# A change to a kernel

A Trainium2 kernel in raw Bass. Each change is traced through the code before it is run; then its result is given, and at the end why.

## The inputs

From the reference program:

~~~python
D_MODEL = 2048
BATCH = 1
SEQ = 256
DEPTH = 1
EPS = 1e-6
SSD_WIDTH = D_MODEL // 2
SSD_HEAD_DIM = 64
SSD_HEADS = SSD_WIDTH // SSD_HEAD_DIM
SSD_GROUPS = 2
SSD_STATE = 128
SSD_CONV = 4
SSD_CHUNK = 128
ATT_WIDTH = D_MODEL - SSD_WIDTH
ATT_HEAD_DIM = 128
ATT_HEADS = ATT_WIDTH // ATT_HEAD_DIM
ATT_KV_HEADS = 4
IDX_HEADS = 16
IDX_HEAD_DIM = 64
IDX_TOPK_MAX = 256
Q_BLOCK = 128
D_FF = 4 * D_MODEL
MIX_WIDTH = SSD_WIDTH + ATT_WIDTH
DT_COL_SCALE = 0.1
N_Z = SSD_WIDTH
N_BC = SSD_GROUPS * SSD_STATE
CONV_CH = SSD_WIDTH + 2 * N_BC
N_DT = SSD_HEADS
N_Q = ATT_HEADS * ATT_HEAD_DIM
N_KV = ATT_KV_HEADS * ATT_HEAD_DIM
N_QI = IDX_HEADS * IDX_HEAD_DIM
N_KI = IDX_HEAD_DIM
N_WI = IDX_HEADS
IN_SIZES = (N_Z, CONV_CH, N_DT, N_Q, N_KV, N_KV, N_QI, N_KI, N_WI)
IN_WIDTH = N_Z + CONV_CH + N_DT + N_Q + 2 * N_KV + N_QI + N_KI + N_WI
N_MIXERS = 4
FOX_HEADS = 16
FOX_HEAD_DIM = D_MODEL // FOX_HEADS
LRU_WIDTH = 2688
LRU_BLOCKS = 16
CONV_WIDTH = 4
LRU_C = 8.0
def setup_inputs(seed=0):
    out = dict(first_inputs(seed))
    for name, value in second_inputs(seed + 1).items():
        if name != "x":
            out[name + "_2"] = value
    return out
def setup_inputs(seed=0):
    import zlib
    import numpy as np
    out = dict(_drawn_inputs(seed))
    spreads = {}
    factors = {'conv_b': 6.945,
     'g_ssd': 12.521,
     'g_q': 8.0,
     'g_k': 8.0,
     'g_kidx': 4.6,
     'g_mlp': 3.274,
     'fox_b_f_2': 24.48,
     'norm_g_2': 8.0}
    for name, (base, spread) in spreads.items():
        noise = np.random.default_rng([zlib.crc32(name.encode()), seed]).standard_normal(out[name].shape)
        drawn = base * np.exp(spread * noise) if base else spread * noise
        out[name] = __import__('jax').numpy.asarray(drawn.astype(out[name].dtype))
    for name, factor in factors.items():
        out[name] = (out[name] * factor).astype(out[name].dtype)
    return out
~~~

## The kernel

This version passes the check below. Parts that the changes do not touch are left out, as marked.

~~~python
from contextlib import ExitStack
import concourse.bass as bass
from concourse import mybir
P = 128
TOK = 256
NT = TOK // P
D = 2048
KT = D // P
EPS = 1e-6
NEG = -1e30
SSD_W, HEADS_S, HD_S, GROUPS, STATE, TAPS = 1024, 16, 64, 2, 128, 4
HPG = HEADS_S // GROUPS
CONV_CH = SSD_W + 2 * GROUPS * STATE
HEADS_A, KV_A, HD = 8, 4, 128
HEADS_I, HD_I = 16, 64
# ... lines 16 to 27 left out
HEADS_F = 16
F = 4 * D
HALF = F // 2
UP = HALF // 512
DOWN = D // 512
# ... lines 33 to 37 left out
PAIR = 2 * 512
SLOTS = HALF // (2 * P)
UNITS = (2, 5, 8, 11, 14)
NU = len(UNITS)
# ... lines 42 to 49 left out
def hybrid_then_fox(nc, x, g_mix, w_in, conv_w, conv_b, dt_bias, a_log, d_skip, g_ssd, g_q, g_k,
# ... lines 51 to 53 left out
    with ctx:
        def sem(name):
            return ctx.enter_context(nc.semaphore(name))
# ... lines 57 to 65 left out
        arena = lined_up(nc.sbuf_base)
        def region(start, *layers):
            end = start
            for layer in layers:
                at = start
                for name, shape, dt in layer:
                    T[name] = nc.alloc_sbuf_tensor_at(name, shape, dt, offset=at)
                    size = 2 if dt == BF16 else 4
                    for n in shape[1:]:
                        size *= n
                    at += -(-size // 32) * 32
                end = max(end, at)
            assert end <= nc.sbuf_usable_end
            return end
        T = {}
        def combinations(start, at, n):
            low = region(start, [("CH" + at, [P, n, 4, P], F32R)])
            return region(low, [("CS" + at, [P, n, 4, P], F32)], [("CL" + at, [P, n, 4, P], F32R)])
        combinations(arena, "x", 4)
# ... lines 85 to 91 stand in the diff
        XH, XL = XHL[:, :, 0, :], XHL[:, :, 1, :]
        arena = lined_up(region(arena, [("raw", slots, F32)], [("wl", slots, F32R)]))
        raw, wl = T["raw"], T["wl"]
        at = region(arena, [("SM", [P, NT, W_SMALL], F32), ("VB", [P, 3 * HEADS_S + HD_I], F32),
                            ("PR", [PARAMS + 3 * KT, P], F32), ("PC", [P, PARAMS], F32),
# ... lines 97 to 101 left out
        at2 = region(at, [("E", [P, HEADS_S, P], F32)], [("GS", [P, SSD_W], F32)])
        at3 = region(at2, [("XC", [P, CONV_CH // P, TOK], F32)], [("PTm", [P, HEADS_A, 3 * P], F32)],
# ... lines 104 to 106 left out
        at = region(at3, [("RCm", [P, TOK], F32), ("SMT", [W_SMALL, TOK], F32)], [("XDD", [P, SSD_W], F32)],
                    [("ST", [P, GROUPS, 512], F32)])
        at = region(at, [("U", [P, CONV_CH // P, TAPS - 1 + TOK], F32)],
                    [("Q", [P, NT, HEADS_A * HD], F32), ("K", [P, NT, KV_A * HD], F32)],
                    [("Z", [P, NT, SSD_W], F32)])
        at = region(at, [("QI", [P, HEADS_I // 2, TOK], F32), ("R", [P, 2, 512], F32)],
                    [("QT", [P, HEADS_A, TOK], F32), ("KTt", [P, KV_A, TOK], F32)])
        at = region(at, [("KI2", [P, NT, 2 * HD_I], F32), ("KIT", [P, TOK], F32), ("SC", [P, 3 * P], F32),
                         ("WK", [P, TOK], F32), ("GT", [P, TOK], F32), ("EQ", [P, TOK], F32),
                         ("CS", [P, TOK], F32), ("M8", [P, 8], F32)],
                    [("Lm", [P, 4, 3 * P], F32), ("V", [P, NT, KV_A * HD], F32)])
        combinations(arena, "b", 4)
        at = region(arena, [("HB", [P, NT, D], F32)], [("FQ", [P, HEADS_F, TOK], F32)])
# ... lines 120 to 122 left out
        at = region(at, [("FK", [P, HEADS_F, TOK], F32)])
        low = region(at, [("NHf", [P, KT, HEADS_F], F32R)])
        region(low, [("NRf", [P, KT, HEADS_F], F32)], [("NLf", [P, KT, HEADS_F], F32R)])
        low = region(at, [("FV", [P, NT, D], F32), ("PTf", [P, HEADS_F, 3 * P], F32)])
        region(low, [("Lf", [P, 2, 3 * P], F32),
# ... lines 128 to 130 left out
                    ("FST", [P, 16], F32), ("RCf", [P, TOK], F32)],
# ... lines 132 to 134 left out
        GR = T["GR"]
        U, Q, K, Z, QI, R, QT, KTt, KI2, KIT = (T[n] for n in "U Q K Z QI R QT KTt KI2 KIT".split())
        SC, WK, GT, EQ, CS, M8, Lm, V = (T[n] for n in "SC WK GT EQ CS M8 Lm V".split())
# ... lines 138 to 145 stand in the diff
        bank = [ctx.enter_context(nc.psum_tensor(f"bank{i}", [P, 512], F32)) for i in range(8)]
        acc = [[bank[0], bank[1]], [bank[2], bank[3]]]
        side = bank[4:8]
        raw_landed = [sem(f"raw_landed{i}") for i in range(4)]
        hi_ready = sem("hi_ready")
        lo_ready = sem("lo_ready")
        chunk_used = sem("chunk_used")
        acc_freed = [[sem(f"acc_freed{p}{b}") for b in range(2)] for p in range(2)]
# ... lines 154 to 163 left out
        fb_landed = sem("fb_landed")
        sums_stored = sem("sums_stored")
        bias_landed = sem("bias_landed")
# ... lines 167 to 172 stand in the diff
        comb_low = sem("comb_low")
        mixed_right = sem("mixed_right")
        mixed_part = sem("mixed_part")
# ... lines 176 to 178 left out
        pair_part = sem("pair_part")
# ... lines 180 to 183 left out
        sum_ready = sem("sum_ready")
        ssq_ready = sem("ssq_ready")
# ... lines 186 to 189 left out
        piece_landed = [sem(f"piece_landed{k}") for k in range(KT)]
# ... lines 191 to 197 left out
        hl_ready = sem("hl_ready")
# ... lines 199 to 226 left out
        B_HALF = UP + 2 * DOWN
        def up_acc(half, n):
            return 2 * n - (1 if half == 0 and n else 0)
        O_DOWN = [up_acc(half, UP) for half in range(2)]
        O_HALF = O_DOWN[0] + DOWN
# ... lines 232 to 244 left out
        for b0 in (B_M1, B_M2):
            for half in range(2):
                first = b0 + half * B_HALF + (half == 0)
# ... lines 248 to 250 left out
        def slot(buffer, b, j):
            high, low = PHASES.get((b, j), PHASES.get(b, (0, 0)))
            at = j * SLOT + ASIDE * (high if buffer is wh else low)
            return buffer[:, at:at + 4 * 512].rearrange("p (k n) -> p k n", n=512)
# ... lines 255 to 289 left out
        for n in range(8):
            use(("xt", 0, n))
# ... lines 292 to 294 left out
        for m in (1, 2):
            for n in range(8):
                use(("xt", m, n))
        for n in sorted(FOX_AT):
            for u in FOX_AT[n]:
# ... lines 300 to 307 stand in the diff
        def after_slot(b, s):
            return 4 * b + s + 1
        def score_heads(g):
# ... lines 311 to 320 left out
        def wait_emptied(eng, name):
            b, n = uses[name]
            eng.wait_ge(side_free[b], n + 1)
# ... lines 324 to 338 left out
        def _(sp):
            def chunk(w, b, j, k0, col):
                if not (isinstance(b, int) and b == 0):
                    sp.wait_ge(chunk_used, 4 * b + j - 3)
                src = w[k0 * P:(k0 + 4) * P, col].rearrange("(k p) n -> p k n", p=P)
                sp.dma_start(slot(raw, b, j), src).then_inc(raw_landed[j], 16)
# ... lines 345 to 347 left out
            def half_panels(w, b, col):
                for j in range(4):
                    sp.wait_ge(chunk_used, 4 * b + j - 3)
                    c, r = col + 256 * (j // 2), 8 * P * (j % 2)
                    sp.dma_start(slot(raw, b, j).rearrange("p a (c n) -> p (a c) n", n=256),
                                 w[r:r + 8 * P, c:c + 256].rearrange("(k p) n -> p k n", p=P))\
                      .then_inc(raw_landed[j], 16)
            def narrow_weights(w, dst, col, width, n0):
                sp.dma_start(dst[:, :, n0:n0 + width], w[:, col:col + width].rearrange("(k p) n -> p k n", p=P))\
                  .then_inc(narrow_landed, 16)
            def mlp(w_a, w_b, b0, last_gain=None):
                for half in range(2):
                    b = b0 + half * B_HALF
                    if half == 0:
                        panel(w_a, b, 0, half * HALF)
# ... lines 363 to 386 stand in the diff
                                          .then_inc(g_landed, 16)
                                    if m == 1:
                                        if j == 0:
                                            sp.wait_ge(x_kept, 64)
                                        at = (slice(0, P), j // 2, slice(1024 * (j % 2), 1024 * (j % 2) + 1024))
                                        sp.dma_start(X[at], kept_x[at]).then_inc(x_back, 16)
            def x_part(i, c0, width):
                cols = slice(c0, c0 + width)
                sp.dma_start(X[:, :, cols], x[0].rearrange("(t p) n -> p t n", p=P)[:, :, cols])\
# ... lines 396 to 418 left out
            for n in range(DOWN):
                panel(fox_w_out[0], B_FOUT + n, 0, 512 * n)
                if n == 0:
                    sp.dma_start(G1[:, :], norm_g[0, 1].unsqueeze(0).broadcast_to([P, D])).then_inc(g1_landed, 16)
            mlp(mlp_w1[0], mlp_w2[0], B_M2, norm_g[0, 3])
            for t in range(NT):
                for q in range(4):
                    cols = slice(512 * q, 512 * q + 512)
                    sp.wait_ge(x_final, 4 * t + q + 1)
                    sp.dma_start(out[0, t * P:(t + 1) * P, cols], X[:, t, cols]).then_inc(out_stored, 16)
            sp.wait_ge(out_stored, 128)
# ... lines 430 to 434 left out
        def _(pool):
            def causal(t):
                pool.memset(t[:, :], 0.0).then_inc(pool_order, 1)
            def causal_select(t):
                for c in (0, 2 * P):
                    last = pool.affine_select(out=t[:, c:c + P], in_=t[:, c:c + P], compare_op=ALU.is_ge,
# ... lines 441 to 466 left out
            pool.wait_ge(chunk_used, 4 * B_FOX)
# ... lines 468 to 493 left out
        def _(act):
# ... lines 495 to 499 left out
            def hi(b, j):
                act.wait_ge(raw_landed[j], landed(b, j))
                act.activation(slot(wh, b, j), slot(raw, b, j), ACT.Copy).then_inc(hi_ready, 1)
            def std(name_in, n_in, name_out, dst, src):
                act.wait_ge(name_in, n_in)
                act.activation(dst, src, ACT.Sqrt).then_inc(name_out, 1)
            def take_quarter(m, q):
                if m == 1:
                    act.wait_ge(chunk_used, 4 * (B_WOUT + DOWN - 1) + q + 1)
                for n in (2 * q, 2 * q + 1):
                    take_pair(m, n)
            def take_pair(m, n):
                wait_full(act, ("xt", m, n))
                for i in range(2):
                    k = 2 * n + i
                    ins = act.activation(XH[:, k, :], side_bank(("xt", m, n))[:, i * TOK:(i + 1) * TOK], ACT.Copy,
                                         scale=gT[:, m * KT + k:m * KT + k + 1])
# ... lines 517 to 527 left out
            def square_sums(which, q, src):
                act.wait_ge(ssq_ready, 4 * which + q + 1)
                after(act.activation(junk[:, :], src[0], ACT.Square, accum_out=ssq[:, 0, q:q + 1]))
                act.activation(junk[:, :], src[1], ACT.Square, accum_out=ssq[:, 1, q:q + 1]).then_inc(ssq_ready, 1)
            def squares(which, q):
                if which == 2:
                    act.wait_ge(chunk_used, 4 * (B_FOUT + q) + 4)
                    square_sums(which, q, [acc[(O_FOUT + q) % 2][t][:, :] for t in range(NT)])
                else:
                    act.wait_ge(sum_ready, 4 * (which - which // 3) + q + 1)
                    src = HB if which == 4 else X
                    square_sums(which, q, [src[:, t, 512 * q:512 * q + 512] for t in range(NT)])
# ... lines 540 to 549 left out
            def take(kind, o, n, b):
                if kind in ("xbc", "fq", "fk"):
                    return
                act.wait_ge(chunk_used, 4 * b + 4)
# ... lines 554 to 557 left out
                src = acc[o % 2][1]
# ... lines 559 to 561 left out
                elif kind in ("k", "v"):
                    dst = {"k": K, "v": V}[kind][:, 1, :]
                elif kind in ("q", "z"):
# ... lines 565 to 567 left out
                if kind in ("k", "q", "z", "v", "fv"):
                    act.wait_ge(step["rs_ready"], 2 if kind == "fv" else 1)
                act.activation(dst, src[0:dst.shape[0], 0:dst.shape[1]], ACT.Copy, scale=rows_root)\
# ... lines 571 to 579 stand in the diff
                        act.activation(TH[:, :, :], TS[:, :, :], ACT.Copy).then_inc(mixed_high, 1)
                    else:
                        hi(b + s // 4, s % 4)
                def whole(u, o, b):
                    act.wait_ge(chunk_used, 4 * b + 4)
                    for k in range(2):
                        act.wait_ge(hl_ready, 2 * u + k + 1)
                        act.activation(RB[:, k, :], acc[o % 2][k][:, :], ACT.Relu).then_inc(acc_freed[o % 2][k], 1)
                def part(u, o, b, j):
                    act.wait_ge(chunk_used, 4 * b + j + 1)
                    for k in range(2):
                        act.wait_ge(hl_ready, 2 * u + k + 1)
                        act.activation(RB[:, k, TOK:], acc[o % 2][k][:, TOK:], ACT.Copy).then_inc(part_ready, 1)
# ... lines 593 to 599 left out
                def hidden(j, half, n, b):
                    if j >= 2:
                        if half == 0 and n == 0:
                            return
                        u, e, wide, tile = up_acc(half, n), 1, False, 4 * n
                    else:
                        n, b = n - 1, b - 1
                        if n < 0:
                            return
                        u, e, wide, tile = up_acc(half, n + 1) - 1, 3, half == 0 and n == 0, 4 * n + 2
                        if wide:
                            tile = 4 * n
# ... lines 612 to 621 stand in the diff
                    else:
                        part(u, o, b, e)
                for half in range(2):
                    b = b0 + half * B_HALF
                    for n in range(UP):
                        for j in range(4):
# ... lines 628 to 651 stand in the diff
                                squares(which, n - 1)
                            if half == 1 and which == 1 and j in ((5, 7) if n == 2 else (5,)):
                                take_quarter(2, (n - 2) * 2 + j // 2 - 2)
                    last = b + UP + 2 * DOWN
                    if half == 0:
                        hi(last, 0)
                        hi(last, 1)
            def piece(k):
                act.wait_ge(piece_landed[k], 16)
                h, w = (slot(z, B_WIN, k // 4)[:, k % 4, :] for z in (wh, raw))
                act.activation(h, w, ACT.Copy).then_inc(piece_high, 1)
            def first_squares(q):
# ... lines 664 to 670 left out
                if q == 3:
                    ins.then_inc(ssq_ready, 1)
# ... lines 673 to 691 left out
            def narrow_hi(m):
                h, came, l = narrow[m]
                act.wait_ge(narrow_landed, 48 if m else 32)
                act.activation(h[:, :, :], came[:, :, :], ACT.Copy).then_inc(narrow_high, 1)
# ... lines 696 to 700 left out
            def conv_start(i):
                wait_emptied(act, "params")
                o = O_WIN + 2 + i // 4
                for t in range(NT):
                    act.wait_ge(acc_freed[o % 2][t], o // 2 + 1)
# ... lines 706 to 716 left out
            def turned(n):
                wait_full(act, ("qkt", n))
                dst = QT[:, 2 * n:2 * n + 2, :] if n < 4 else KTt[:, 2 * n - 8:2 * n - 6, :]
                free(act.activation(dst.rearrange("p h t -> p (h t)"), side_bank(("qkt", n))[:, :], ACT.Copy,
                                    scale=PC[:, 60:61] if n < 4 else PC[:, 61:62]), ("qkt", n))
            def gate(g):
                for t in range(NT):
                    o = O_WIN + 8 + g
                    act.wait_ge(acc_freed[o % 2][t], o // 2 + 1)
# ... lines 726 to 936 left out
        def _(dve):
# ... lines 938 to 942 left out
            def lo(b, j):
                dve.wait_ge(hi_ready, split(b, j))
                dve.tensor_tensor(slot(wl, b, j), slot(raw, b, j), slot(wh, b, j).bitcast(F32), ALU.subtract)\
                   .then_inc(lo_ready, 1)
# ... lines 947 to 953 left out
            def mean_square(m, n_ssq):
                dve.wait_ge(ssq_ready, n_ssq)
                after(dve.tensor_reduce(rstd[:, m, :], ssq[:, :, :], AX, ALU.add))
                return dve.tensor_scalar(rstd[:, m, :], rstd[:, m, :], 1.0 / D, EPS, ALU.mult, ALU.add)
            def inverse_square(m, n_ssq):
                after(mean_square(m, n_ssq))
                after(dve.reciprocal(rstd[:, m, :], rstd[:, m, :]))
# ... lines 961 to 1003 left out
            def add_panel(o, b, q, dst, scale=None, first=False):
                dve.wait_ge(chunk_used, 4 * b + 4)
                cols = slice(512 * q, 512 * q + 512)
                for t in range(NT):
                    src = acc[o % 2][t][:, :]
# ... lines 1009 to 1015 left out
                    ins.then_inc(acc_freed[o % 2][t], 1)
            def take(kind, o, n, b):
                dve.wait_ge(chunk_used, 4 * b + 4)
                if kind == "z" and n == 0:
                    wait_full(dve, ("qkt", 5))
                src = acc[o % 2][0]
# ... lines 1022 to 1029 left out
                if kind in ("xbc", "fq", "fk"):
# ... lines 1031 to 1033 left out
                    for k in range(2):
                        f = slice(4 * n + 2 * k, 4 * n + 2 * k + 2)
                        dst = U[:, f, TAPS - 1:] if kind == "xbc" else {"fq": FQ, "fk": FK}[kind][:, f, :]
                        src = acc[o % 2][k][:, :].rearrange("p (f t) -> p f t", f=2)
                        dve.scalar_tensor_tensor(out=dst, in0=src, scalar=SCALE if kind == "fq" else 1.0,
                                                 in1=along[:, :].unsqueeze(1).broadcast_to([P, 2, TOK]),
                                                 op0=ALU.mult, op1=ALU.mult).then_inc(acc_freed[o % 2][k], 1)
                elif kind == "qi":
                    dve.tensor_copy(dst, src[:, :]).then_inc(acc_freed[o % 2][0], 1)
                else:
                    c = rstd[:, 2 if kind == "fv" else 0, 0:1]
                    dve.tensor_scalar(dst, src[:, 0:dst.shape[1]], c, None, ALU.mult)\
                       .then_inc(acc_freed[o % 2][0], 1)
# ... lines 1047 to 1074 left out
            def mlp(b0, o0, u0, dst, m):
                scale = rstd[:, m, :]
                def square(u, o, wide):
                    for k in range(2):
                        if wide:
                            dve.wait_ge(acc_freed[o % 2][k], o // 2 + 1)
                            dve.tensor_tensor(RB[:, k, :], RB[:, k, :], RB[:, k, :], ALU.mult).then_inc(sq_ready, 1)
                        else:
                            dve.wait_ge(hl_ready, 2 * u + k + 1)
                            dve.wait_ge(part_ready, 2 * (u - u // U_HALF[1] - (1 if u % U_HALF[1] else 0)) + k + 1)
                            dve.tensor_tensor(RB[:, k, 0:TOK], acc[o % 2][k][:, 0:TOK], RB[:, k, TOK:], ALU.add)\
                               .then_inc(acc_freed[o % 2][k], 1)
                    if not wide:
                        for k in range(2):
                            dve.wait_ge(acc_freed[o % 2][k], o // 2 + 1)
# ... lines 1090 to 1092 left out
                def low(u, tile, wide):
                    f = 2 if wide else 1
                    for k in range(2):
                        dve.wait_ge(hh_ready, 2 * u + k + 1)
                        at = slice(tile + f * k, tile + f * k + f)
                        dve.tensor_tensor(hl[:, at, :], RB[:, k, 0:f * TOK].rearrange("p (f t) -> p f t", f=f),
                                          hh[:, at, :].bitcast(F32), ALU.subtract).then_inc(hl_ready, 1)
                def hidden(j, half, n):
                    if j >= 2:
                        if half == 0 and n == 0:
                            return
                        u, wide, tile = up_acc(half, n), False, 4 * n
                    else:
                        n = n - 1
                        if n < 0:
                            return
# ... lines 1109 to 1129 stand in the diff
                    dve.wait_ge(comb_part, 2 * n + 1)
# ... lines 1131 to 1147 stand in the diff
                    dve.tensor_tensor(TS[:, 0, :], w[0], w[1], ALU.add).then_inc(mixed_part, 1)
                    dve.tensor_tensor(w[1], w[1], w[3], ALU.add).then_inc(mixed_right, 1)
                    dve.wait_ge(mixed_part, 2 * n + 1)
                    dve.tensor_tensor(TS[:, 1, :], TS[:, 0, :], w[3], ALU.add).then_inc(mixed_part, 1)
                    dve.wait_ge(mixed_part, 2 * n + 2)
                    dve.tensor_tensor(TS[:, 2, :], TS[:, 1, :], w[2], ALU.add).then_inc(mixed_sums, 1)
                    dve.wait_ge(mixed_sums, n + 1)
                    lo(b + s // 4, j)
# ... lines 1156 to 1186 stand in the diff
                    add(0, 0, side[0][:, :])
# ... lines 1188 to 1197 stand in the diff
                        for j in range(4):
# ... lines 1199 to 1220 stand in the diff
                                    summed(od + n - 1)
                            if half == 1 and j in ((5, 7) if n == 2 else (5,)):
                                q = (n - 2) * 2 + j // 2 - 2
                                if m == 1:
# ... lines 1225 to 1232 stand in the diff
                        lo(last, 1)
                        add_panel(od + DOWN - 1, last - 1, DOWN - 1, dst, scale, m == 3)
            def summed(o):
                for t in range(NT):
                    dve.wait_ge(acc_freed[o % 2][t], o // 2 + 1)
                dve.engine_nop().then_inc(sum_ready, 1)
# ... lines 1239 to 1271 left out
            def step_sizes():
                T = DTS
# ... lines 1274 to 1285 left out
            def score_add(g):
                t, per, hs = score_heads(g)
                wait_emptied(dve, ("score", g))
                for i in range(per):
                    h, width = hs[i], P * (t + 1)
                    src, w = R[:, g % 2, width * i:width * (i + 1)], SM[:, t, HD_I + h:HD_I + h + 1]
# ... lines 1292 to 1324 left out
            def head_squares(src, half, at, o):
                for t in range(NT):
                    dve.wait_ge(acc_freed[o % 2][t], o // 2 + 1)
# ... lines 1328 to 1357 left out
            def inputs(c):
                for half in range(2):
                    wait_full(dve, ("xst", 2 * c + half))
                    src = heads(side_bank(("xst", 2 * c + half))[:, :], HD_S)
# ... lines 1362 to 1480 left out
            def fox_logs():
                narrow_rows(2)
                dve.wait_ge(fb_landed, 16)
                T = FS
# ... lines 1485 to 1621 left out
            def last_gain(q):
# ... lines 1623 to 1658 left out
            for t in range(NT):
                if t == 0:
                    dve.wait_ge(first_tokens, 1)
                else:
                    dve.wait_ge(chunk_used, 4 * B_END)
# ... lines 1664 to 1666 left out
                dve.wait_ge(ssq_ready, 20)
# ... lines 1668 to 1678 left out
                for q in range(4):
                    cols = slice(512 * q, 512 * q + 512)
                    dve.scalar_tensor_tensor(out=X[:, t, cols], in0=HB[:, t, cols], scalar=mine,
                                             in1=X[:, t, cols], op0=ALU.mult, op1=ALU.add).then_inc(x_final, 1)
        @block.tensor
        def _(pe):
            def acc_wait(o, n=None):
                n = o // 2 if n is None else n
                if not (isinstance(n, int) and n == 0):
                    for t in range(2):
                        pe.wait_ge(acc_freed[o % 2][t], n)
# ... lines 1690 to 1701 left out
            def cols(b, j, o_par, first, last, k0):
# ... lines 1703 to 1705 left out
                mm.then_inc(chunk_used, 1)
            def half_cols(b, o):
                for j in range(4):
                    x, e = o + j // 2, j % 2
                    if e == 0:
                        acc_wait(x)
# ... lines 1712 to 1722 left out
                    mm.then_inc(chunk_used, 1)
# ... lines 1724 to 1739 left out
            def opening_panel():
# ... lines 1741 to 1745 left out
                for k in range(KT):
                    if k % 2:
                        wait_emptied(pe, ("xt", 0, k // 2))
# ... lines 1749 to 1752 left out
                    if k % 4 == 3:
                        mm.then_inc(chunk_used, 1)
                    if k == 0 or k % 2 and k < KT - 3:
                        turn_first(k // 2 + (2 if k else 1))
            def turn_quarter(m, q):
                pe.wait_ge(sum_ready, 4 * (m - 1) + q + 1)
                for n in (2 * q, 2 * q + 1):
                    turn_pair(m, n)
            def turn_pair(m, n):
                wait_free(pe, ("xt", m, n))
# ... lines 1763 to 1767 left out
            def first_panel(form, m, b, o, plan={}):
# ... lines 1769 to 1772 left out
                for j in range(4):
                    if j == 0:
                        acc_wait(o)
                    wait_emptied(pe, ("xt", m, 2 * j))
                    wait_emptied(pe, ("xt", m, 2 * j + 1))
# ... lines 1778 to 1783 left out
            def panel(form, b, o, plan={}, slot=0):
                acc_wait(o)
# ... lines 1786 to 1791 left out
            def three(bk, a, w, first=False, last=False):
                pe.matmul(bk[:, :], a[0], w[0], start=first, stop=False)
                pe.matmul(bk[:, :], a[0], w[1], start=False, stop=False)
                return pe.matmul(bk[:, :], a[1], w[0], start=False, stop=last)
            def eight(b, s):
                j = s % 4
                pe.wait_ge(lo_ready, split(b + s // 4, j))
                for k in range(2):
                    for t in range(NT):
                        a = [z[:, 2 * s + k, t * P:(t + 1) * P] for z in (hh, hl)]
                        for c in range(2):
# ... lines 1803 to 1812 stand in the diff
                a11, a12 = ([z[:, 2 * s + k, 0:P] for z in (hh, hl)] for k in range(2))
                a22 = [z[:, 2 * s + 1, P:2 * P] for z in (hh, hl)]
                p1, q6, q7, p5 = acc[o % 2][0], acc[o % 2][1], acc[(o + 1) % 2][0], acc[(o + 1) % 2][1]
                pe.wait_ge(lo_ready, split(b + s // 4, j))
                three(p1, a11, w11, first, last)
                three(side[0], a12, w21)
                pe.wait_ge(comb_low, n + 1)
                three(side[1], s4, w22)
                three(q7, s3, w_right, first, last)
                pe.wait_ge(mixed_low, n + 1)
                three(p5, s1, t1, first, last)
                three(q6, s2, t2, first, last)
                three(side[2], a22, t4).then_inc(chunk_used, 1)
# ... lines 1826 to 1853 stand in the diff
                            if half == 1 and m == 1 and j in ((3, 5) if n == 2 else (3,)):
                                turn_quarter(2, (n - 2) * 2 + j // 2 - 1)
                if m == 3:
# ... lines 1857 to 1873 left out
            def attn_values(a, h, PT):
                wait_emptied(pe, ("PT", a, h))
                o = fox_acc(8 + h // 4) if a else (O_WIN + 10)
                if not a or h % 4 == 0:
                    for t in range(NT):
                        pe.wait_ge(acc_freed[o % 2][t], o // 2 + 1)
# ... lines 1880 to 1898 left out
            def fill(name):
# ... lines 1900 to 1914 left out
                elif kind == "narrow_rows":
                    m = name[1]
                    src = FTT if m else SMT
# ... lines 1918 to 1978 left out
                elif kind == "qkt":
                    n = name[1]
                    pe.wait_ge(step["qk_normed"], 6 if n >= 4 else 4 if n >= 2 else 2)
                    src, h0 = (Q, 2 * n) if n < 4 else (K, 2 * n - 8)
# ... lines 1983 to 1987 left out
                elif kind == "S":
                    a, h = name[1:]
                    if a:
                        if h < 4:
                            for t in range(NT):
                                pe.wait_ge(acc_freed[O_FOX % 2][t], O_FOX // 2 + 1)
# ... lines 1994 to 2002 left out
                else:
                    pe.wait_ge(step["lf_ready"], 1)
                    pe.wait_ge(consts_ready, 4)
                    first, second = FS[:, 7, 0:HEADS_F], FS[:, 7, HEADS_F:]
# ... lines 2007 to 2069 left out
~~~

## The check

Each version is built for the chip and then run in the instruction-level simulator with its race detector on. The run must end, and the outputs must be finite and agree with the reference within bounds. A version can fail by a data race, a semaphore race, a deadlock, NaN or inf, wrong values, a read of memory that it has not written, or a refusal by the build. The simulator fills memory that was never written with NaN and refuses most reads of bytes that still belong to an earlier tile.

## Change 1, to the kernel above

~~~diff
--- before.py
+++ after.py
@@ -85,7 +85,7 @@
         arena = region(arena, [("X", [P, NT, D], F32)])
         low = region(arena, [("TH", [P, 3, 512], F32R)])
         region(region(low, [("TS", [P, 3, 512], F32)], [("TL", [P, 3, 512], F32R)]), [("G", [P, D], F32)])
-        arena = region(arena, [("XHL", [P, KT, 2, TOK], F32R)])
+        arena = region(arena, [("XHL", [P, KT, 2, TOK], F32R)], [("XK", [P, 6, 2, TOK], F32)])
         slots = [P, 3 * SLOT + 4 * 512 + (TURNS - 1) * ASIDE]
         arena = lined_up(region(arena, [("wh", slots, F32R)]))
         X, XHL, TH, TS, TL, wh = (T[n] for n in "X XHL TH TS TL wh".split())
@@ -138,8 +138,10 @@
         HB, FQ, hh, hl, RB, FK, G1, FV, PTf = (T[n] for n in "HB FQ hh hl RB FK G1 FV PTf".split())
         Lf, FS, FB, CT, BT, Uf, ONE = (T[n] for n in "Lf FS FB CT BT Uf ONE".split())
         kept_x = nc.dram_tensor("kept_x", (TOK, D), F32).ap().rearrange("(t p) n -> p t n", p=P)
+        kept_turned = nc.dram_tensor("kept_turned", (P, 6 * 2 * TOK), F32).ap()\
+            .rearrange("p (k s t) -> p k s t", k=6, s=2)
         sums = nc.dram_tensor("key_sums", (HEADS_F, TOK), F32).ap()
-        FST, G = T["FST"], T["G"]
+        FST, G, XK = T["FST"], T["G"], T["XK"]
         narrow = {0: (T["NHm"], T["NRm"], T["NLm"]), 2: (T["NHf"], T["NRf"], T["NLf"])}
         SMT, FTT = T["SMT"], T["FTT"]
         RCm, RCf = T["RCm"], T["RCf"]
@@ -167,6 +169,8 @@
         bias_ready = sem("bias_ready")
         x_kept = sem("x_kept")
         x_back = sem("x_back")
+        turned_kept = sem("turned_kept")
+        turned_back = sem("turned_back")
         comb_part = sem("comb_part")
         comb_sums = sem("comb_sums")
         comb_high = sem("comb_high")
@@ -300,8 +304,10 @@
                 use(u)
         for n in range(8):
             use(("xt", 3, n))
-        def unit(m, i):
-            return NU * (m // 3) + i
+        def pair_count(m, half):
+            return 2 * (m // 3) + half
+        def unit(m, half, i):
+            return NU * pair_count(m, half) + i
         def combos(m, i):
             at, n = ("g", 0) if i == 4 else (("b", "x")[m // 3], i)
             return (T[c + at][:, n, :, :] for c in ("CS", "CH", "CL"))
@@ -363,24 +369,33 @@
                     else:
                         half_panels(w_a, b, half * HALF)
                     for n in range(1, UP):
+                        if half == 0 and last_gain is not None and n < 3:
+                            sp.wait_ge(sum_ready, 12)
+                            for c in range(2):
+                                at = (slice(0, P), n - 1, slice(1024 * c, 1024 * c + 1024))
+                                sp.dma_start(kept_x[at], X[at]).then_inc(x_kept, 16)
                         half_panels(w_a, b + n, half * HALF + 512 * n)
-                        if half == 0 and last_gain is not None and n < 5:
-                            sp.wait_ge(sum_ready, 12)
-                            at = (slice(0, P), (n - 1) // 2, slice(1024 * ((n - 1) % 2), 1024 * ((n - 1) % 2) + 1024))
-                            sp.dma_start(kept_x[at], X[at]).then_inc(x_kept, 16)
-                    if half:
-                        for i in range(SLOTS):
-                            bi, j = b + UP + i // 4, i % 4
-                            sp.wait_ge(chunk_used, 4 * bi + j - 3)
-                            r = HALF + 2 * P * i
-                            sp.dma_start(slot(raw, bi, j).rearrange("p (k c) n -> p k (c n)", k=2),
-                                         w_b[r:r + 2 * P, 0:PAIR].rearrange("(k p) n -> p k n", p=P))\
-                              .then_inc(raw_landed[j], 16)
-                    for n in range(2 * half, DOWN):
+                        if half == 0 and n == 3:
+                            for i in range(3):
+                                wait_emptied(sp, ("xt", 1 if last_gain is None else 3, i))
+                            if last_gain is not None:
+                                sp.wait_ge(turned_back, 16)
+                            sp.dma_start(kept_turned, XK[:, :, :, :]).then_inc(turned_kept, 16)
+                    for i in range(SLOTS):
+                        bi, j = b + UP + i // 4, i % 4
+                        sp.wait_ge(chunk_used, 4 * bi + j - 3)
+                        r = half * HALF + 2 * P * i
+                        sp.dma_start(slot(raw, bi, j).rearrange("p (k c) n -> p k (c n)", k=2),
+                                     w_b[r:r + 2 * P, 0:PAIR].rearrange("(k p) n -> p k n", p=P))\
+                          .then_inc(raw_landed[j], 16)
+                    for n in range(2, DOWN):
                         for m in range(2):
                             for j in range(4):
                                 k0 = half * HT + 16 * m + 4 * j
                                 chunk(w_b, b + UP + 2 * n + m, j, k0, slice(512 * n, 512 * n + 512))
+                                if half == 0 and n == 2 and m == 0 and j == 3:
+                                    sp.wait_ge(turned_kept, 16 if last_gain is None else 32)
+                                    sp.dma_start(XK[:, :, :, :], kept_turned).then_inc(turned_back, 16)
                                 if half and last_gain is not None and n == 2:
                                     if m == 0 and j == 3:
                                         sp.dma_start(G[:, :], last_gain.unsqueeze(0).broadcast_to([P, D]))\
@@ -571,9 +586,9 @@
                    .then_inc(acc_freed[o % 2][1], 1)
             def mlp(b0, o0, u0, which):
                 m = 3 if which == 4 else 1
-                def pair_slot(b, s):
+                def pair_slot(b, s, half):
                     if s in UNITS:
-                        i = unit(m, UNITS.index(s))
+                        i = unit(m, half, UNITS.index(s))
                         act.wait_ge(mixed_right, i + 1)
                         hi(b + s // 4, s % 4)
                         act.wait_ge(mixed_sums, i + 1)
@@ -612,10 +627,10 @@
                     o, u = o0 + half * O_HALF + u, u0 + half * U_HALF[0] + u
                     if j % 2:
                         high(u, tile, wide)
-                        if half and tile // 2 in UNITS:
+                        if tile // 2 in UNITS:
                             i = UNITS.index(tile // 2)
                             cs, ch, cl = combos(m, i)
-                            act.wait_ge(comb_sums, unit(m, i) + 1)
+                            act.wait_ge(comb_sums, unit(m, half, i) + 1)
                             act.activation(ch, cs, ACT.Copy).then_inc(comb_high, 1)
                     elif wide:
                         whole(u, o, b)
@@ -628,24 +643,22 @@
                             if n or j >= (2 if half else 3):
                                 hi(b + n, j)
                             hidden(j, half, n, b + n)
-                    if half:
-                        od = o0 + O_HALF + O_DOWN[1]
-                        for s in range(SLOTS):
-                            pair_slot(b + UP, s)
-                            if s < 2:
-                                hidden(s, half, UP, b + UP)
-                        hi(b + UP + 4, 0)
-                        act.wait_ge(chunk_used, after_slot(b + UP, UNITS[-1]))
-                        act.activation(RB[:, 0, :], acc[od % 2][0][:, :], ACT.Copy)\
-                           .then_inc(acc_freed[od % 2][0], 1)
-                    for n in range(2 * half, DOWN):
+                            if which == 4 and half == 0 and n == 1 and j < 2:
+                                squares(3, 2 * j)
+                                squares(3, 2 * j + 1)
+                    od = o0 + half * O_HALF + O_DOWN[half]
+                    for s in range(SLOTS):
+                        pair_slot(b + UP, s, half)
+                        if s < 2:
+                            hidden(s, half, UP, b + UP)
+                    hi(b + UP + 4, 0)
+                    act.wait_ge(chunk_used, after_slot(b + UP, UNITS[-1]))
+                    act.activation(RB[:, 0, :], acc[od % 2][0][:, :], ACT.Copy)\
+                       .then_inc(acc_freed[od % 2][0], 1)
+                    for n in range(2, DOWN):
                         for j in range(8):
-                            if not half or n > 2 or j:
+                            if n > 2 or j:
                                 hi(b + UP + 2 * n + j // 4, j % 4)
-                            if n == 0 and j < 2:
-                                hidden(j, half, UP, b + UP)
-                            if which == 4 and half == 0 and n == 0 and 3 <= j < 7:
-                                squares(3, j - 3)
                             if half == 1 and j == 3:
                                 if n == 2:
                                     squares(which, 0)
@@ -1109,21 +1122,22 @@
                         u, wide = up_acc(half, n + 1) - 1, half == 0 and n == 0
                         tile = 4 * n if wide else 4 * n + 2
                     o, u = o0 + half * O_HALF + u, u0 + half * U_HALF[0] + u
-                    mixed = half and tile // 2 in UNITS
+                    mixed = tile // 2 in UNITS
                     if j % 2:
                         low(u, tile, wide)
                         if mixed:
-                            combos_low(UNITS.index(tile // 2))
+                            combos_low(half, UNITS.index(tile // 2))
                     else:
                         square(u, o, wide)
                         if mixed:
-                            combos_sums(UNITS.index(tile // 2), u)
-                def combos_sums(i, u):
+                            combos_sums(half, UNITS.index(tile // 2), u)
+                def combos_sums(half, i, u):
                     cs, ch, cl = combos(m, i)
                     a11, a21, a12, a22 = (RB[:, k, t * P:(t + 1) * P] for k in range(2) for t in range(2))
-                    n = unit(m, i)
+                    n = unit(m, half, i)
                     if m == 3:
                         dve.wait_ge(x_kept, 64)
+                        dve.wait_ge(ssq_ready, 17)
                     dve.wait_ge(sq_ready, 2 * u + 2)
                     dve.tensor_tensor(cs[:, 0, :], a22, a21, ALU.subtract).then_inc(comb_part, 1)
                     dve.tensor_tensor(cs[:, 2, :], a21, a11, ALU.subtract)
@@ -1131,17 +1145,19 @@
                     dve.tensor_tensor(cs[:, 1, :], a11, cs[:, 0, :], ALU.add).then_inc(comb_part, 1)
                     dve.wait_ge(comb_part, 2 * n + 2)
                     dve.tensor_tensor(cs[:, 3, :], a12, cs[:, 1, :], ALU.subtract).then_inc(comb_sums, 1)
-                def combos_low(i):
+                def combos_low(half, i):
                     cs, ch, cl = combos(m, i)
-                    dve.wait_ge(comb_high, unit(m, i) + 1)
+                    dve.wait_ge(comb_high, unit(m, half, i) + 1)
                     dve.tensor_tensor(cl, cs, ch.bitcast(F32), ALU.subtract).then_inc(comb_low, 1)
-                def pair_slot(b, s):
+                def pair_slot(b, s, half):
                     j = s % 4
                     if s not in UNITS:
                         lo(b + s // 4, j)
                         return
                     i = UNITS.index(s)
-                    n = unit(m, i)
+                    n = unit(m, half, i)
+                    if half == 0:
+                        dve.wait_ge(turned_kept, 16 * (1 + m // 3))
                     w = [slot(raw, b + s // 4, j)[:, q, :] for q in range(4)]
                     dve.wait_ge(raw_landed[j], landed(b + s // 4, j))
                     dve.wait_ge(chunk_used, after_slot(b, UNITS[i - 1]) if i else 4 * b)
@@ -1156,31 +1172,33 @@
                     dve.wait_ge(mixed_high, n + 1)
                     dve.tensor_tensor(TL[:, :, :], TS[:, :, :], TH[:, :, :].bitcast(F32), ALU.subtract)\
                        .then_inc(mixed_low, 1)
-                def add(t, c, src):
+                def add(t, c, src, first=False):
                     d = dst[:, t, 512 * c:512 * c + 512]
+                    if first:
+                        return dve.tensor_scalar(d, src, scale[:, t:t + 1], None, ALU.mult)
                     return dve.scalar_tensor_tensor(out=d, in0=src, scalar=scale[:, t:t + 1], in1=d,
                                                     op0=ALU.mult, op1=ALU.add)
-                def products(b, o):
+                def products(b, o, half):
                     r0, r1 = RB[:, 0, :], RB[:, 1, :]
                     q6, q7, p5 = acc[o % 2][1], acc[(o + 1) % 2][0], acc[(o + 1) % 2][1]
-                    c = 6 * (m // 3)
+                    c, first = 6 * pair_count(m, half), m == 3 and half == 0
                     dve.wait_ge(chunk_used, after_slot(b, UNITS[-1]))
                     dve.wait_ge(acc_freed[o % 2][0], o // 2 + 1)
                     dve.tensor_tensor(r1, q6[:, :], r0, ALU.subtract).then_inc(acc_freed[o % 2][1], 1)
-                    add(0, 0, r0).then_inc(pair_part, 1)
+                    add(0, 0, r0, first).then_inc(pair_part, 1)
                     dve.wait_ge(acc_freed[o % 2][1], o // 2 + 1)
                     dve.wait_ge(pair_part, c + 1)
                     dve.tensor_tensor(r0, r1, p5[:, :], ALU.subtract).then_inc(pair_part, 1)
                     dve.wait_ge(pair_part, c + 2)
-                    add(0, 1, r0).then_inc(pair_part, 1)
+                    add(0, 1, r0, first).then_inc(pair_part, 1)
                     dve.tensor_tensor(r1, r1, q7[:, :], ALU.add).then_inc(acc_freed[(o + 1) % 2][0], 1)
                     dve.wait_ge(acc_freed[(o + 1) % 2][0], (o + 1) // 2 + 1)
                     dve.wait_ge(pair_part, c + 3)
                     dve.tensor_tensor(r0, r1, p5[:, :], ALU.subtract).then_inc(acc_freed[(o + 1) % 2][1], 1)
                     dve.wait_ge(acc_freed[(o + 1) % 2][1], (o + 1) // 2 + 1)
-                    add(1, 1, r0).then_inc(pair_part, 1)
-                def direct(b):
-                    c = 6 * (m // 3)
+                    add(1, 1, r0, first).then_inc(pair_part, 1)
+                def direct(b, half):
+                    c, first = 6 * pair_count(m, half), m == 3 and half == 0
                     dve.wait_ge(chunk_used, 4 * (b + 4))
                     dve.wait_ge(pair_part, c + 4)
                     dve.tensor_tensor(RB[:, 0, :], side[2][:, :], RB[:, 1, :], ALU.subtract).then_inc(pair_part, 1)
@@ -1188,10 +1206,11 @@
                     add(0, 1, side[1][:, :])
                     add(1, 1, side[3][:, :])
                     dve.wait_ge(pair_part, c + 5)
-                    add(1, 0, RB[:, 0, :]).then_inc(pair_part, 1)
+                    add(1, 0, RB[:, 0, :], first).then_inc(pair_part, 1)
                     dve.wait_ge(pair_part, c + 6)
-                    for q in range(2):
-                        dve.engine_nop().then_inc(sum_ready, 1)
+                    if half:
+                        for q in range(2):
+                            dve.engine_nop().then_inc(sum_ready, 1)
                 for half in range(2):
                     b, od = b0 + half * B_HALF, o0 + half * O_HALF + O_DOWN[half]
                     for n in range(UP):
@@ -1199,22 +1218,21 @@
                             if n or j >= (2 if half else 3):
                                 lo(b + n, j)
                             hidden(j, half, n)
-                    if half:
-                        for s in range(SLOTS):
-                            pair_slot(b + UP, s)
-                            if s < 2:
-                                hidden(s, half, UP)
-                        lo(b + UP + 4, 0)
-                        products(b + UP, od)
-                    for n in range(2 * half, DOWN):
+                    for s in range(SLOTS):
+                        pair_slot(b + UP, s, half)
+                        if s < 2:
+                            hidden(s, half, UP)
+                        if half == 0 and m == 3 and s == 7:
+                            inverse_square(3, 17)
+                    lo(b + UP + 4, 0)
+                    products(b + UP, od, half)
+                    for n in range(2, DOWN):
                         for j in range(8):
-                            if not half or n > 2 or j:
+                            if n > 2 or j:
                                 lo(b + UP + 2 * n + j // 4, j % 4)
-                            if n == 0 and j < 2:
-                                hidden(j, half, UP)
-                            if half and n == 2 and j == 1:
-                                direct(b + UP)
-                            elif n > 0 and j == 1:
+                            if n == 2 and j == 1:
+                                direct(b + UP, half)
+                            elif j == 1:
                                 add_panel(od + n - 1, b + UP + 2 * n - 1, n - 1, dst, scale,
                                           m == 3 and half == 0)
                                 if half == 1:
@@ -1225,8 +1243,6 @@
                                     low_quarter(2, q)
                                 else:
                                     last_gain(q)
-                            if half == 0 and n == 0 and m == 3 and j == 7:
-                                inverse_square(3, 17)
                     last = b + UP + 2 * DOWN
                     if half == 0:
                         lo(last, 0)
@@ -1803,10 +1819,10 @@
                             mm = three(side[2 * t + c], a, [slot(z, b + s // 4, j)[:, 2 * k + c, :] for z in (wh, wl)],
                                        s == 0 and k == 0, s == SLOTS - 1 and k == 1)
                 mm.then_inc(chunk_used, 1)
-            def seven(m, b, s, o):
+            def seven(m, half, b, s, o):
                 j, i = s % 4, UNITS.index(s)
                 cs, ch, cl = combos(m, i)
-                n, first, last = unit(m, i), i == 0, i == NU - 1
+                n, first, last = unit(m, half, i), i == 0, i == NU - 1
                 w11, w_right, w21, w22 = ([slot(z, b + s // 4, j)[:, q, :] for z in (wh, wl)] for q in range(4))
                 t1, t2, t4 = ([z[:, q, :] for z in (TH, TL)] for q in range(3))
                 s1, s2, s3, s4 = ([z[:, q, :] for z in (ch, cl)] for q in range(4))
@@ -1826,28 +1842,27 @@
             def mlp(m, b0, o0, u0):
                 for half in range(2):
                     b, o, u = b0 + half * B_HALF, o0 + half * O_HALF, u0 + half * U_HALF[0]
+                    if half:
+                        pe.wait_ge(turned_back, 16 * (1 + m // 3))
                     for n in range(UP):
                         if half == 0 and n == 0:
                             first_panel(cols, m, b, o)
                         else:
                             for j in half_cols(b + n, o + up_acc(half, n)):
                                 pass
-                    if half:
-                        for s in range(SLOTS):
-                            pe.wait_ge(hl_ready, 2 * (u + s) + 2)
-                            if s == UNITS[0]:
-                                acc_wait(o + O_DOWN[1])
-                                acc_wait(o + O_DOWN[1] + 1)
-                            if s in UNITS:
-                                seven(m, b + UP, s, o + O_DOWN[1])
-                            else:
-                                eight(b + UP, s)
-                    for n in range(2 * half, DOWN):
+                    for s in range(SLOTS):
+                        pe.wait_ge(hl_ready, 2 * (u + (s if half else max(s - 1, 0))) + 2)
+                        if s == UNITS[0]:
+                            acc_wait(o + O_DOWN[half])
+                            acc_wait(o + O_DOWN[half] + 1)
+                        if s in UNITS:
+                            seven(m, half, b + UP, s, o + O_DOWN[half])
+                        else:
+                            eight(b + UP, s)
+                    for n in range(2, DOWN):
                         on = o + O_DOWN[half] + n
                         acc_wait(on)
                         for j in range(8):
-                            if n == 0:
-                                pe.wait_ge(hl_ready, 2 * (u + up_acc(half, j + 1)) + 2)
                             if m == 3 and half == 1 and n == DOWN - 1 and j > 5:
                                 continue
                             rows(b + UP + 2 * n + j // 4, j % 4, on % 2, j == 0, j == 7, 4 * j, hh, hl)
~~~

### Trace

1. Hunks in order.
- XK, [P,6,2,TOK] F32, is laid at XHL's start.
- DRAM `kept_turned` and XK are named; semaphores `turned_kept` and `turned_back` are added.
- `unit(m, half, i)` now numbers 5 units per (m, half), through `pair_count`.
- SP: the kept_x DMAs move to n=1,2; XK is saved at n=3; pair-slot loads run in both halves; XK is restored after chunk (n=2, m=0, j=3).
- ACT: `pair_slot`, combination highs and the RB copy run in both halves; squares(3, ·) move to n=1.
- DVE: `combos_*`, `pair_slot`, `products` and `direct` run in both halves; `first` selects an overwrite; inverse_square(3,17) moves to s=7.
- PE: `seven`/`eight` run in both halves, with a `turned_back` wait and a new hl_ready index.

2. What needs saving? TH, TS/TL and G start at the `arena` where XHL starts, because neither `region` result is assigned to arena. TH is 3*512*4 = 6144 bytes and TS/TL the next 6144, so 12288 in all. One k of XHL is 2*256*4 = 2048 bytes, and six make 12288. XK covers exactly the bytes TH/TS/TL destroy. G begins at 12288 and is loaded only under `if half and last_gain is not None`. XK adds no space, being smaller than XHL.

3. Is XHL complete when saved? SP waits `wait_emptied(sp, ("xt", ..., i))` for i=0..2, which are k=0..5. PE's `first_panel` relies on that same wait before it reads those tiles. The lines that increment side_free after XL are left out. Both ends of the DMA are F32, so no cast arises on an SP queue; an XHL destination would have been F32R, and the Trainium skill's DMA page gives casts to GpSimd alone.

4. Can TS be written too early in half 0? DVE waits `turned_kept` ≥ 16*(1+m//3): 16 for m=1, 32 for m=3. It also waits `chunk_used` ≥ 4*b at i=0, with b = b+UP, so every up-projection matmul has finished with XHL. TH follows mixed_sums and TL follows mixed_high, so both inherit the order.

5. Restore. The chunk with j=3 of panel b+UP+4 waits chunk_used ≥ 4*(b+UP+4)+3-3, which means all 16 slots are done, the last `seven` (s=14) included. TH and TL have no reader left then, and the TS reads preceded mixed_low. PE waits turned_back 16 or 32 before half 1. The second save waits turned_back 16, so kept_turned is not overwritten under its reader. Each DMA is complete before the next on its semaphore, so one semaphore per direction holds.

6. Combinations of m=3 lie over X: CHx is 4*4*128*4 = 8192 bytes and CSx/CLx 8192, together X's 16384. First half-0 write: n=1, j=2 gives tile 4, tile//2 = 2, unit 0. X's readers are SP's save, ACT's squares and PE's transposes. DVE waits x_kept 64 and ssq_ready 17. The transposes belong to the first panel, and u=1 waits on part_ready, which ACT raises after chunks of b+1. All three are closed.

7. Do those waits deadlock? SP issues two X DMAs at n=1, then half_panels(b+1), whose highest wait is 4*(b+1)+0 = 4b+4, the first panel alone; then come the other two DMAs before half_panels(b+2). ACT at n=1 runs squares(3,0..3) at j=0,1, ahead of its part at j=2. Those need sum_ready 9..12, which precede this MLP. The last leaves ssq_ready at 17, as inverse_square(3,17) already expected. Nothing on the way asks for DVE's j=2 work.

8. Is the scale ready for `products`? For m=3, inverse_square(3,17) stands at s=7, ahead of products on DVE. For m=1, no printed MLP line computes rstd[:,1,:], and the old half-0 add_panel used it at n=1, so it is set before the call.

9. Hidden tiles. In half 0, u=0 is wide and makes tiles 0..3, so s=0 and 1; s=2 has u=1; s=15 has u=14. `max(s - 1, 0)` gives 0,0,1,...,14. No unit has s below 2, so RB is always in the narrow form that combos_sums slices. s=14 is tile 28 at n=7, j=2; s=15 is tile 30, done by hidden(s<2, UP).

10. Accumulators. O_DOWN[0] = 15. Pairs use od (p1, q6) and od+1 (q7, p5), each freed once per bank: ACT frees p1, DVE q6, q7 and p5. The straight panels use od+2 and od+3, so O_HALF = 19 still fits. acc_wait(o+15) and (o+16) need accumulators o+13 and o+14, freed by hidden at n=7 and at s=0. Weight panels stay UP+2*DOWN = 16: four of slots, four of n=2,3. hi and lo run in the same order on both engines.

11. Side banks in half 0. `eight` at s=0 starts all four with start=True; the xt fills were emptied before the first panel ended. Half 1 writes them again only after lo_ready of later chunks, which DVE raises behind direct's reads.

12. RB is reused in half 1: could ACT's `part` overwrite RB while half 0's direct reads it? ACT waits chunk_used 4b+2 of half 1, which needs lo(last,1). DVE issues that after direct, and direct ends with `dve.wait_ge(pair_part, c + 6)`. The read is complete by then.

13. Counts. pair_part rises by six per (m, half): four in products, two in direct, and c = 6*pair_count is 0, 6, 12, 18. comb_part rises by two per unit, with n running 0..19. sum_ready must not rise in half 0, and `if half:` guards the nops.

14. First writes to HB at m=3: products overwrite (0,0), (0,1), (1,1); direct then adds side[0], side[1], side[3] there and overwrites (1,0). Columns 1024 on come from add_panel with first=True. No quarter is accumulated before it is set, and the pair_part c+4 wait orders the additions behind the overwrites.

15. m=1 half 0 uses "b", over mixer storage. The mixer's output projection precedes the first panel on PE, and DVE's u=1 follows chunks of b+1. Combination "g" for unit 4 is placed in a left-out line; the printed lines show no live tensor under it in half 0. Half 1's rewrite of the combination buffers follows PE's half-0 slots through chunk_used.

16. Weighing: no fault is found. The riskiest new access is the XK restore over TH/TL, closed by the j=3 chunk's wait for all slots and by `pe.wait_ge(turned_back, 16 * (1 + m // 3))`. The residue is the unseen place of "g" and of ACT's junk buffer. The forecast is a pass.

Verdict before the run: it passes the check (chance of passing: 82 in 100).

### Result

The version read memory that it had not written, or went out of bounds.

~~~text
RuntimeError: Attempt to read data for sbuf tensor XK_58 (id: 20) accessed memory that's potentially conflicting with
  - XHL_57 (line 72, 
~~~

## Trying a fix

The message names a read of `XK_58` (id 20) whose bytes still belong to `XHL_57`. Line 72 goes with XHL and is the allocation inside `region`; the text is cut after it. The change lays XK, six k of 2048 bytes, on XHL's first 12288 bytes. These were written as XH and XL, yet the save `sp.dma_start(kept_turned, XK[:, :, :, :])` reads them as XK before XK has been written. The restore has the mirrored slip: it writes XK, and half 1's matmuls read XHL. The save must read XHL itself, viewed as F32. The restore must give the bytes back to XHL before PE. A direct SP write would need F32 data in an F32R operand, so ACT copies XK to XHL in place, as TL already replaces TS, and signals PE.

~~~diff
--- before.py
+++ after.py
@@ -172,4 +172,5 @@
         turned_kept = sem("turned_kept")
         turned_back = sem("turned_back")
+        turned_rounded = sem("turned_rounded")
         comb_part = sem("comb_part")
         comb_sums = sem("comb_sums")
@@ -381,5 +382,5 @@
                             if last_gain is not None:
                                 sp.wait_ge(turned_back, 16)
-                            sp.dma_start(kept_turned, XK[:, :, :, :]).then_inc(turned_kept, 16)
+                            sp.dma_start(kept_turned, XHL[:, 0:6, :, :].bitcast(F32)).then_inc(turned_kept, 16)
                     for i in range(SLOTS):
                         bi, j = b + UP + i // 4, i % 4
@@ -668,4 +669,6 @@
                     last = b + UP + 2 * DOWN
                     if half == 0:
+                        act.wait_ge(turned_back, 16 * (1 + m // 3))
+                        act.activation(XHL[:, 0:6, :, :], XK[:, :, :, :], ACT.Copy).then_inc(turned_rounded, 1)
                         hi(last, 0)
                         hi(last, 1)
@@ -1844,5 +1847,5 @@
                     b, o, u = b0 + half * B_HALF, o0 + half * O_HALF, u0 + half * U_HALF[0]
                     if half:
-                        pe.wait_ge(turned_back, 16 * (1 + m // 3))
+                        pe.wait_ge(turned_rounded, 1 + m // 3)
                     for n in range(UP):
                         if half == 0 and n == 0:
~~~

The save now reads the tensor that owns the bytes, and ACT's copy owns them again before PE's half 1. The values were stored as F32R, so a second rounding should leave them alone. ACT waits for a DMA that SP issues inside half 0, hence no cycle. The new semaphore counts 1, then 2. Remaining risks are the four-dimensional bitcast, and a fault the first one hid, chiefly the left-out place of combination "g". Chance of passing: 70 in 100.

The patched version passed the check.

The run confirms the patch as a whole in the simulator; it was not run on a chip. The save alters only the name under which the same bytes are read. The ACT copy rewrites restored F32R values in place and adds order: PE and ACT's `hi(last, 0)` now follow it. It is needed here because the restore still writes XK and half 1's matmuls read XHL. The try's reason for it, that a direct SP write needs an F32R operand, does not hold: a `bitcast(F32)` view of XHL is an F32 destination. The pair work in half 0 stays.

## Why change 1 failed

The rule comes from the message and the statement of the check: most reads, this save's among them, must not touch bytes that belong to another tensor. Equal addresses and complete waits do not satisfy it.

Before the change, half 0 used none of TH, TS and TL, so XHL kept its bytes and its readers named XHL.

Only the checker objects. The failing and the patched save name the same start, shape and F32 bytes to the DMA, behind the same waits. The patched save therefore quiets the check and mends no fault that a chip would meet.

The trace in hindsight. Step 2 showed that "XK covers exactly the bytes TH/TS/TL destroy" and took the alias as sound. Step 3 asked whether XHL was complete, never who had written those bytes as XK before the first read. A search for XK's uses in the diff gives the save, then the restore, so the first read has no writer of that name.

Step 3 also argued that "an XHL destination would have been F32R", as if a second tensor were needed. The kernel already prints `slot(wh, b, j).bitcast(F32)`, a view that keeps the owner. The cast rule concerns a float32r destination, which such a view avoids; the patched version uses the view for the save only.

Step 16 found no fault and called the restore the riskiest access; the refused save comes earlier. Steps 5 and 7 on order and step 13 on counts hold.

To carry over. When a change lays a new tensor name over live bytes to move them, check at each read under that name that the last write of those bytes was made under it too. An older write is not enough: at m=3 the save would follow m=1's restore into XK, but XHL is written in between. A bitcast view of the owning tensor keeps reader and writer the same to this simulator.
